# A change to a kernel

A Trainium2 kernel in Tile for eight cores. Each change is traced through the code before it is run; then its result is given, and at the end why.

## The inputs

From the reference program:

~~~python
D_MODEL = 2048
BATCH = 1
SEQ = 256
DEPTH = 2
CHUNK = 64
Q_BLOCK = 128
N_MIXERS = 2
N_ATTN_LAYERS = (DEPTH + 1) // 2
N_GDN_LAYERS = DEPTH // 2
RMS_EPS = 1e-6
DIFF_HEADS = D_MODEL // 256
DIFF_HEAD_DIM = 128
DIFF_QK_DIM = 2 * DIFF_HEADS * DIFF_HEAD_DIM
DIFF_V_DIM = DIFF_HEADS * 2 * DIFF_HEAD_DIM
LAMBDA_STD = 0.1
GDN_HEAD_DIM = 128
GDN_QK_HEADS = D_MODEL // 128
GDN_V_HEADS = 2 * GDN_QK_HEADS
GDN_REPEAT = GDN_V_HEADS // GDN_QK_HEADS
GDN_KEY_DIM = GDN_QK_HEADS * GDN_HEAD_DIM
GDN_VALUE_DIM = GDN_V_HEADS * GDN_HEAD_DIM
GDN_CONV = 4
GDN_IN_DIM = 2 * GDN_KEY_DIM + 2 * GDN_VALUE_DIM + 2 * GDN_V_HEADS
D_FF = ((8 * D_MODEL // 3 + 127) // 128) * 128
FFN_CONV = 3
kernel_name = 'hybrid_diffattn_gdn_convffn'
~~~

The reference program's inputs, by name, type and shape, before any split over the cores:

~~~text
x: bfloat16 [1, 256, 2048]
mixer_norm: bfloat16 [2, 2048]
ffn_norm: bfloat16 [2, 2048]
diff_w_qkv: bfloat16 [1, 2048, 6144]
diff_q_norm: bfloat16 [1, 128]
diff_k_norm: bfloat16 [1, 128]
diff_lambda_q1: bfloat16 [1, 128]
diff_lambda_k1: bfloat16 [1, 128]
diff_lambda_q2: bfloat16 [1, 128]
diff_lambda_k2: bfloat16 [1, 128]
diff_subln: bfloat16 [1, 256]
diff_w_o: bfloat16 [1, 2048, 2048]
gdn_w_in: bfloat16 [1, 2048, 12352]
gdn_conv_w: bfloat16 [1, 4, 8192]
gdn_A_log: bfloat16 [1, 32]
gdn_dt_bias: bfloat16 [1, 32]
gdn_norm: bfloat16 [1, 128]
gdn_w_out: bfloat16 [1, 4096, 2048]
ffn_w_up: bfloat16 [2, 2048, 11008]
ffn_conv_w: bfloat16 [2, 3, 11008]
ffn_conv_b: bfloat16 [2, 11008]
ffn_w_down: bfloat16 [2, 5504, 2048]
~~~

## The kernel

This version passes the check below. Parts that the changes do not touch are left out, as marked.

~~~python
import numpy as np
import ml_dtypes
from concourse import mybir
import concourse.bass as bass
A = mybir.AluOpType
F = mybir.ActivationFunctionType
BF = mybir.dt.bfloat16
FH = mybir.dt.float16
FP = mybir.dt.float32
X_ = mybir.AxisListType.X
AXES = ("core_a", "core_b", "hbm")
def input_shard_spec():
    return {
        "diff_w_o": (None, None, AXES),
        "ffn_w_down": (None, None, AXES),
        "gdn_w_out": (None, None, AXES),
        "ffn_norm": (None, AXES),
    }
def _consts():
    j = np.arange(128)[:, None]
    i = np.arange(128)[None, :]
    us = (j < i).astype(np.float32)
# ... lines 23 to 36 left out
def kernel(tc, ins, outs):
    nc = tc.nc
    V, S, T, P = nc.vector, nc.scalar, nc.tensor, nc.gpsimd
    GRP = [list(range(8))]
# ... lines 41 to 50 left out
    def nosync(a, b):
        tc.add_manual_dep(a.ins, b.ins.name,
                          mybir.DependencyInfo(mybir.DependencyClass.NoSync, mybir.DependencyReason.DATA), reason="order")
    def table(name):
        p = S.preload_act_table_set(name)
        for u in tab["users"]:
            nosync(p, u)
        tab["pre"], tab["users"] = p, []
    def tact(*a, **k):
        i = S.activation(*a, **k)
        nosync(i, tab["pre"])
        tab["users"].append(i)
        return i
    def wdma(o, i):
        d = nc.sync.dma_start(out=o, in_=i)
        if gate[0] is not None:
            tc.add_manual_dep(d.ins, gate[0].ins.name,
                              mybir.DependencyInfo(mybir.DependencyClass.Sync, mybir.DependencyReason.DATA),
                              reason="gate")
    with tc.sbuf_pool(name="sb", bufs=1) as pool, tc.psum_pool(name="pp", bufs=1) as pp:
        def sb(name, shape, dt=BF):
            return pool.tile(shape, dt, name=name)
        def mmb(name, shape=(128, 512), dt=FP):
            return pp.tile(list(shape), dt, name=name, tag="mm", bufs=6)
        def smb(name, shape=(128, 512), dt=FP):
            return pp.tile(list(shape), dt, name=name, tag="sm", bufs=2)
# ... lines 77 to 79 left out
        WZ = sb("WZ", [128, 16, 512])
        UP = sb("UP", [128, 16, 1392])
        DN = sb("DN", [128, 6, 8, 256])
        BIG = sb("BIG", [128, 6, 8, 256])
        XT = sb("XT", [128, 2, 8, 256])
        wqkv = B1[:].rearrange("p (k c) -> p k c", k=16)
        xnat = B3[:, 0:4096].rearrange("p (t c) -> p t c", t=2)
        h0 = B3[:, 4096:8192].bitcast(FH).rearrange("p (k t) -> p k t", k=16)
        cb = sb("cb", [128, 7 * 128])
        cf = sb("cf", [128, 3 * 128], FP)
        bias = sb("bias", [128, 384])
        identb, us, ui, m32, m32t, o64t, o128t = [cb[:, i * 128:(i + 1) * 128] for i in range(7)]
        identf, utri, onesf = [cf[:, i * 128:(i + 1) * 128] for i in range(3)]
        identh = sb("identh", [128, 128], FH)
        onesb = sb("onesb", [128, 2])
# ... lines 95 to 104 left out
        V0 = sb("V0", [16, 128])
        V1 = sb("V1", [15, 128])
        V2 = B2[0:16, 5120:5824]
        V3 = B2[0:4, 4096:5120]
# ... lines 109 to 116 left out
        for n in (1, 0, 2):
            for kg in range(4):
                ks = slice(kg * 4, kg * 4 + 4)
                wdma(wqkv[:, ks, n * 256:(n + 1) * 256], dq[:, ks, bass.ds(pid * 256 + n * 2048, 256)])
        nc.scalar.dma_start(out=V1[0:2, :], in_=rows(ins["diff_subln"][0]))
        nc.scalar.dma_start(out=V1[2:3, :], in_=ins["diff_q_norm"][:, :])
        nc.scalar.dma_start(out=V1[3:4, :], in_=ins["diff_k_norm"][:, :])
        nc.scalar.dma_start(out=bias[:], in_=biasd[bass.ds(pida, 1), :, :].rearrange("a p c -> (a p) c"))
        for n, nm in enumerate(("q1", "k1", "q2", "k2")):
            nc.gpsimd.dma_start(out=V1[4 + n:5 + n, :], in_=ins["diff_lambda_" + nm][:, :])
        nc.gpsimd.dma_start(out=V1[8:12, :], in_=ins["ffn_norm"].rearrange("l (j p) -> (l j) p", p=128))
        nc.gpsimd.dma_start(out=V1[12:14, :], in_=rows(ins["mixer_norm"][1, bass.ds(pidp * 256, 256)]))
        nc.gpsimd.dma_start(out=V1[14:15, :], in_=ins["gdn_norm"][:, :])
        nc.gpsimd.dma_start(out=cf[:], in_=cfd[:, :])
        nc.gpsimd.dma_start(out=cb[:, 128:896], in_=cbd[:, 128:896])
# ... lines 132 to 139 left out
            wdma(V3[:, 512:1024], ins["gdn_conv_w"][0][:, bass.ds(pid * 512 + 4096, 512)])
        wo = B2[:, 0:4096].rearrange("p (k c) -> p k c", k=16)
        wo_d = ins["diff_w_o"][0].rearrange("(k p) c -> p k c", p=128)
        for kg in range(2):
            wdma(wo[:, kg * 8:kg * 8 + 8, :], wo_d[:, kg * 8:kg * 8 + 8, :])
        def load_up(l, parts=((0, 0), (0, 1), (0, 2), (0, 3), (0, 4), (1, 0), (1, 1), (1, 2), (1, 3), (1, 4))):
            d = ins["ffn_w_up"][l].rearrange("(r j p) c -> j p r c", p=128, j=2)
            u = UP[:].rearrange("p (r j) c -> j p r c", j=2)
            for j, rg in parts:
                if rg == 4:
                    wdma(u[j][:, :, 688:752], d[j][:, :, bass.ds(pid * 688 + 6128, 64)])
                    continue
                rs = slice(rg * 2, rg * 2 + 2)
                wdma(u[j][:, rs, 0:688], d[j][:, rs, bass.ds(pid * 688, 688)])
                wdma(u[j][:, rs, 752:1392], d[j][:, rs, bass.ds(pid * 688 + 5504, 640)])
        def load_dn(l, pieces=(0, 1, 5, 2, 3, 4)):
            d = ins["ffn_w_down"][l].rearrange("(r q) c -> r q c", q=688)
            for t in pieces:
                if t == 5:
                    wdma(DN[16:64, 5, :, :], d[:, 640:688, :].rearrange("r p c -> p r c"))
                    continue
                for rg in range(2):
                    rs = slice(rg * 4, rg * 4 + 4)
                    wdma(DN[:, t, rs, :], d[rs, t * 128:(t + 1) * 128, :].rearrange("r p c -> p r c"))
        load_up(0, ((0, 0), (0, 1), (0, 2), (0, 3), (0, 4), (1, 0)))
        V.tensor_copy(identh[:], identb)
        C0 = sb("C0", [128, 16], FP)
        C1 = sb("C1", [128, 15], FP)
        ps = smb("psV0", (128, 512), BF)
        T.transpose(ps[:, 0:16], V0[:], identb[0:16, 0:16])
        V.tensor_copy(C0[:], ps[:, 0:16])
        msx = sb("msx", [128, 2], FP)
        junkb = BIG[:, 5].rearrange("p r c -> p (r c)")
        junk = sb("junk", [128, 256])
        dnf = DN[:, 2:6].rearrange("p a r c -> p (a r c)")
        dno = [0]
        def dsb(shape, dt=BF):
            n = int(np.prod(shape)) * (2 if dt == FP else 1)
            v = dnf[:, dno[0]:dno[0] + n]
            dno[0] += n
            if dt != BF:
                v = v.bitcast(dt)
            return v
        for k in range(16):
            pt = mmb("pt%d" % k, (128, 256), BF)
            for t in range(2):
                T.transpose(pt[:, t * 128:(t + 1) * 128], xnat[:, t, k * 128:(k + 1) * 128], identb)
            if k % 2 == 0:
                V.tensor_scalar(h0[:, k, :], pt[:], C0[:, k:k + 1], None, op0=A.mult)
            else:
                last_ev = S.activation(h0[:, k, :], pt[:], F.Copy, scale=C0[:, k:k + 1])
        for t in range(2):
            nosync(S.activation(junkb, xnat[:, t, :], F.Square, accum_out=msx[:, t:t + 1]), last_ev)
        mx = sb("mx", [128, 2], FP)
        V.tensor_scalar(mx[:], msx[:], 1.0 / 2048, 1e-6, op0=A.mult, op1=A.add)
# ... lines 195 to 197 left out
        V.tensor_scalar(emx[:], mx[:], 1e-6, None, op0=A.mult)
        tact(lx[:], mx[:], F.Ln)
        tact(rsx[:], lx[:], F.Exp, scale=-0.5)
        ssq = sb("ssq", [128, 2, 4], FP)
        rq = sb("rq", [128, 2, 4], FP)
        vt = dsb([512]).rearrange("p (a b) -> p a b", a=2)
        qn = dsb([1024], FH).rearrange("p (a b c) -> p a b c", a=2, b=4)
        qT = dsb([1024], FH).rearrange("p (a b) -> p a b", a=4)
        qgain = sb("qgain", [128, 1], FP)
        pqkv = {}
        for n in (1, 0, 2):
            pq = mmb("pq%d" % n)
            pqkv[n] = pq
            for k in range(16):
                for t in range(2):
                    T.matmul(pq[:, t * 256:(t + 1) * 256], h0[:, k, t * 128:(t + 1) * 128],
                             wqkv[:, k, n * 256:(n + 1) * 256], start=(k == 0 and t == 0), stop=(k == 15),
                             skip_group_check=True)
            if n == 1:
                ps = smb("psV1", (128, 512), BF)
                T.transpose(ps[:, 0:15], V1[:], identb[0:15, 0:15])
                V.tensor_copy(C1[:], ps[:, 0:15])
                V.tensor_scalar(qgain[:], C1[:, 2:3], 128.0 ** -0.5, None, op0=A.mult)
                lamp = sb("lamp", [128, 2], FP)
                V.tensor_tensor(lamp[:, 0:1], C1[:, 4:5], C1[:, 5:6], op=A.mult)
                V.tensor_tensor(lamp[:, 1:2], C1[:, 6:7], C1[:, 7:8], op=A.mult)
            if n == 2:
                psl = smb("psl")
                T.matmul(psl[:, 0:2], onesf, lamp[:], start=True, stop=True)
                continue
            for t in range(2):
                for m in range(2):
                    S.activation(junk[:, 0:128], pq[:, t * 256 + m * 128:t * 256 + (m + 1) * 128], F.Square,
                                 accum_out=ssq[:, t, n * 2 + m:n * 2 + m + 1])
            rr = rq[:, :, n * 2:n * 2 + 2]
            for t in range(2):
                V.tensor_scalar(rq[:, t, n * 2:n * 2 + 2], ssq[:, t, n * 2:n * 2 + 2], 1.0 / 128, emx[:, t:t + 1],
                                op0=A.mult, op1=A.add)
            tact(rr, rr, F.Ln)
            tact(rr, rr, F.Exp, scale=-0.5)
            for t in range(2):
                for m in range(2):
                    c = n * 2 + m
                    V.tensor_scalar(qn[:, t, c, :], pq[:, t * 256 + m * 128:t * 256 + (m + 1) * 128],
                                    rq[:, t, c:c + 1], None, op0=A.mult)
        for c in (2, 3, 0, 1):
            pt = mmb("ptq%d" % c, (128, 256), FH)
            for t in range(2):
                T.transpose(pt[:, t * 128:(t + 1) * 128], qn[:, t, c, :], identh[:])
            g_ = qgain[:] if c < 2 else C1[:, 3:4]
            if c % 2 == 0:
                V.tensor_scalar(qT[:, c, :], pt[:], g_, None, op0=A.mult)
            else:
                S.activation(qT[:, c, :], pt[:], F.Copy, scale=g_)
        lame = sb("lame", [128, 2], FP)
        tact(lame[:], psl[:, 0:2], F.Exp)
        nlam = sb("nlam", [128, 1], FP)
        V.tensor_tensor(nlam[:], lame[:, 1:2], lame[:, 0:1], op=A.subtract)
# ... lines 256 to 259 left out
        for s in range(2):
            psc = mmb("psc%d" % s)
            T.matmul(psc[:, 0:384], identb, bias[:], start=True, stop=False, skip_group_check=True)
            T.matmul(psc[:, 0:128], qT[:, s, 0:128], qT[:, 2 + s, 0:128], start=False, stop=False, skip_group_check=True)
            T.matmul(psc[:, 128:384], qT[:, s, 128:256], qT[:, 2 + s, 0:256], start=False, stop=True, skip_group_check=True)
            for qb, sl in ((0, slice(0, 128)), (1, slice(128, 384))):
                ix = qb * 2 + s
# ... lines 267 to 274 left out
        for qb, sl in ((0, slice(0, 128)), (1, slice(128, 384))):
            S.activation(pexp[:, 1, sl], pexp[:, 1, sl], F.Copy, scale=rl[:, qb * 2 + 1:qb * 2 + 2])
            lastc = V.scalar_tensor_tensor(aa[:, sl], pexp[:, 0, sl], rl[:, qb * 2:qb * 2 + 1], pexp[:, 1, sl], op0=A.mult, op1=A.add)
        for t in range(2):
            nosync(V.tensor_scalar(vt[:, t, :], pqkv[2][:, t * 256:(t + 1) * 256], rsx[:, t:t + 1], None, op0=A.mult), lastc)
        pat = mmb("pat", (128, 384), BF)
        for n in range(3):
            T.transpose(pat[:, n * 128:(n + 1) * 128], aa[:, n * 128:(n + 1) * 128], identb)
        V.tensor_copy(aT, pat[:])
        po = mmb("po")
# ... lines 285 to 291 left out
        tact(sso[:], sso[:], F.Ln)
        tact(sso[:], sso[:], F.Exp, scale=-0.5)
        on = dsb([512]).rearrange("p (a b) -> p a b", a=2)
        for t in range(2):
            if t == 0:
                V.tensor_scalar(on[:, t, :], po[:, t * 256:(t + 1) * 256], sso[:, t:t + 1], None, op0=A.mult)
            else:
                S.activation(on[:, t, :], po[:, t * 256:(t + 1) * 256], F.Copy, scale=sso[:, t:t + 1])
        oT = sb("oT", [128, 2, 256])
        with tc.collective(replica_groups=GRP, shared_outs=[BIG[:, 0], BIG[:, 1]], sems=2) as cc:
            for j in range(2):
                pt = mmb("pto%d" % j, (128, 256), BF)
                for t in range(2):
                    T.transpose(pt[:, t * 128:(t + 1) * 128], on[:, t, j * 128:(j + 1) * 128], identb)
                V.tensor_scalar(oT[:, j, :], pt[:], C1[:, j:j + 1], 0.8, op0=A.mult, op1=A.mult)
                cc.remote_dma_broadcast_einops(BIG[:, j], oT[:, j, :], remote_sem=cc.sems[j], repeat="R p f -> S p R f")
            for j in range(2):
                cc.wait_inc(cc.sems[j], 16, acquire=[BIG[:, j]])
        V.memset(DN[0:16, 5, :, :], 0.0)
        C2 = sb("C2", [128, 7, 16], FP)
        C3 = sb("C3", [128, 8, 4], FP)
        pc = smb("pc", (128, 512), BF)
        for n in range(7):
            lo = n * 128 if n < 5 else (624 if n == 5 else 560)
            w = 64 if n == 5 else 128
            T.transpose(pc[0:w, n * 16:(n + 1) * 16], V2[:, lo:lo + w], identb[0:16, 0:16])
        V.tensor_copy(C2[:, 0:5, :], pc[:, 0:80].rearrange("p (a b) -> p a b", b=16))
        V.tensor_copy(C2[0:64, 5, :], pc[0:64, 80:96])
        V.tensor_copy(C2[:, 6, :], pc[:, 96:112])
        pc3 = smb("pc3", (128, 512), BF)
        for n in range(8):
            T.transpose(pc3[:, n * 4:(n + 1) * 4], V3[:, n * 128:(n + 1) * 128], identb[0:4, 0:4])
        V.tensor_copy(C3[:], pc3[:, 0:32].rearrange("p (a b) -> p a b", b=4))
        wqk = B3[:].rearrange("p (k c) -> p k c", k=16)
# ... lines 326 to 329 left out
        def load_small():
            with nc.allow_non_contiguous_dma("gates"):
                wdma(wba[:, :, 0:4], win[:, :, bass.ds(pid * 4 + 12288, 4)])
                wdma(wba[:, :, 4:8], win[:, :, bass.ds(pid * 4 + 12320, 4)])
                wdma(adt[:, 0, :], ins["gdn_A_log"][0:1, bass.ds(pid * 4, 4)].partition_broadcast(128))
                wdma(adt[:, 1, :], ins["gdn_dt_bias"][0:1, bass.ds(pid * 4, 4)].partition_broadcast(128))
        def load_qk():
            for kg in range(4):
                ks = slice(kg * 4, kg * 4 + 4)
                for n in range(2):
                    wdma(wqk[:, ks, n * 256:(n + 1) * 256], win[:, ks, bass.ds(pid * 256 + n * 2048, 256)])
        def load_v(kgs=(0, 1, 2, 3)):
            for kg in kgs:
                ks = slice(kg * 4, kg * 4 + 4)
                wdma(wv[:, ks, :], win[:, ks, bass.ds(pid * 512 + 4096, 512)])
        def load_z():
            for kg in range(4):
                ks = slice(kg * 4, kg * 4 + 4)
                wdma(WZ[:, ks, :], win[:, ks, bass.ds(pid * 512 + 8192, 512)])
        def load_wout():
            for kg in range(4):
                wdma(wout[:, kg * 8:kg * 8 + 8, :], wout_d[:, kg * 8:kg * 8 + 8, :])
        def hook_a(i):
            gate[0] = i
            load_up(0, ((1, 1), (1, 2), (1, 3), (1, 4)))
        def hook_up0(i):
            gate[0] = i
            load_dn(0)
            load_small()
        def hook_b(i):
            gate[0] = i
            load_qk()
            load_v((0, 1))
        xo = sb("xo", [128, 2, 256], FP)
        xg = sb("xg", [128, 2, 256])
        xog = sb("xog", [128, 2, 256], FP)
        sq = sb("sq", [128, 2, 256])
        st = sb("st", [128, 2], FP)
        stall = sb("stall", [128, 8, 2], FP)
        stsum = sb("stsum", [128, 2], FP)
        rT = sb("rT", [128, 2], FP)
        rB = sb("rB", [128, 256], FP)
        def mix_down(nm, ktiles, gcol, first, early_a=None, early_b=None, hook=None):
            pst = smb("pst" + nm)
            pms = [mmb("pd%s%d" % (nm, m), (128, 256)) for m in range(2)]
            seen = [0, 0]
            tot = [sum(1 for q in ktiles if q[0] == m) for m in range(2)]
            with tc.collective(replica_groups=GRP, shared_outs=[XT[:, 0], XT[:, 1], stall[:]], sems=3) as cc:
                if first:
                    for m in range(2):
                        for t in range(2):
                            T.matmul(pms[m][:, t * 128:(t + 1) * 128], xown[:, t, m * 128:(m + 1) * 128], identb,
                                     start=(t == 0), stop=False, skip_group_check=True)
                def flush(m):
                    pm = pms[m]
                    if first:
                        V.tensor_scalar(xg[:, m, :], pm[:], gcol[m], None, op0=A.mult)
                    else:
                        V.scalar_tensor_tensor(xg[:, m, :], pm[:], gcol[m], xog[:, m, :], op0=A.mult, op1=A.add)
                    cc.remote_dma_broadcast_einops(XT[:, m], xg[:, m, :], remote_sem=cc.sems[m], repeat="R p f -> S p R f")
                    if first:
                        S.activation(xo[:, m, :], pm[:], F.Copy)
                    else:
                        V.tensor_tensor(xo[:, m, :], pm[:], xo[:, m, :], op=A.add)
                    S.activation(sq[:, m, :], xo[:, m, :], F.Square)
                for (m, w, a, ts_) in ktiles:
                    i_ = T.matmul(pms[m][:, ts_], w[:, m * 128:(m + 1) * 128], a, start=(seen[m] == 0 and not first),
                             stop=(seen[m] == tot[m] - 1), skip_group_check=True)
                    if hook and m == 0 and seen[m] == 0:
                        hook(i_)
                    seen[m] += 1
                    if seen[m] == tot[m]:
                        flush(m)
                cc.wait_inc(cc.sems[0], 16, acquire=[XT[:, 0]])
                if early_a:
                    early_a()
                for m in range(2):
                    for t in range(2):
                        T.matmul(pst[:, t:t + 1], sq[:, m, t * 128:(t + 1) * 128], onesb[:, 0:1],
                                 start=(m == 0 and t == 0), stop=(m == 1 and t == 1), skip_group_check=True)
                V.tensor_copy(st[:], pst[:, 0:2])
                cc.remote_dma_broadcast_einops(stall[:], st[:], remote_sem=cc.sems[2], repeat="R p f -> S p R f")
                if early_b:
                    early_b()
                cc.wait_inc(cc.sems[1], 16, acquire=[XT[:, 1]])
                cc.wait_inc(cc.sems[2], 16, acquire=[stall[:]])
        def next_xog(gcol):
            for m in range(2):
                S.activation(xog[:, m, :], xo[:, m, :], F.Copy, scale=gcol[m])
        def rstd_bcast(nm, hook=None):
            i_ = V.tensor_reduce(stsum[:], stall[:].rearrange("p r t -> p t r"), X_, A.add)
            if hook:
                hook(i_)
            V.tensor_scalar(stsum[:], stsum[:], 1.0 / 2048, 1e-6, op0=A.mult, op1=A.add)
            P.tensor_tensor(rT[:], stsum[:], nhalf[:, 0:2], op=A.pow)
            pr = smb("pr" + nm)
            for t in range(2):
                T.matmul(pr[:, t * 128:(t + 1) * 128], rT[:, t:t + 1].broadcast_to([128, 128]), identf,
                         start=(t == 0), stop=(t == 1), skip_group_check=True)
            S.activation(rB[:], pr[:, 0:256], F.Copy)
        ub = sb("ub", [128, 2, 2, 258], FH)
        tb = sb("tb", [128, 2, 2, 256], FH)
        tc1 = sb("tc1", [128, 2, 2, 256], FH)
        tc0 = sb("tc0", [128, 2, 2, 256], FH)
        V.memset(ub[:, :, :, 0:2], 0.0)
        act = sb("act", [128, 6, 256])
        sil = sb("sil", [128, 2, 256])
        class Up:
            def __init__(self, l, nm):
                self.l, self.nm = l, nm
                self.banks = None
            def run(self, t, j):
                if self.banks is None:
                    self.banks = {}
                if t not in self.banks:
                    self.banks[t] = mmb("up%s%d" % (self.nm, t))
                bank = self.banks[t]
                for r in range(8):
                    k = r * 2 + j
                    for s in range(2 if t < 5 else 1):
                        lh = UP[:, k, s * 752 + t * 128: s * 752 + (t + 1) * 128] if t < 5 else UP[:, k, 624:752]
                        i_ = T.matmul(bank[:, s * 256:(s + 1) * 256], lh, XT[:, j, r, :],
                                      start=(j == 0 and r == 0 and s == 0), stop=(j == 1 and r == 7),
                                      skip_group_check=True)
            def early_a(self):
                self.run(5, 0)
                self.run(0, 0)
            def early_b(self):
                for t in range(1, 4):
                    self.run(t, 0)
            def finish(self, hook=None):
                l = self.l
                order = [0, 1, 5, 2, 3, 4]
                with tc.collective(replica_groups=GRP,
                                   shared_outs=[BIG[:, t] if t < 5 else BIG[0:64, t] for t in range(6)], sems=6) as cc:
                    for n, t in enumerate(order):
                        if n == 4:
                            self.run(4, 0)
                        self.run(t, 1)
                        if n == 0:
                            rstd_bcast(self.nm, hook)
                        self.evac(t, n % 2, cc)
                    for t in order:
                        cc.wait_inc(cc.sems[t], 16, acquire=[BIG[:, t] if t < 5 else BIG[0:64, t]])
            def evac(self, t, z, cc):
                l, bank = self.l, self.banks[t]
                u, a2, a1, a0 = ub[:, z], tb[:, z], tc1[:, z], tc0[:, z]
                if t < 5:
                    V.tensor_tensor(u[:, :, 2:258], bank[:].rearrange("p (s c) -> p s c", s=2),
                                    rB[:].unsqueeze(1).broadcast_to([128, 2, 256]), op=A.mult)
                    for s in (1, 0):
                        col = lambda i: C2[:, t, s * 8 + i:s * 8 + i + 1]
                        S.activation(a2[:, s], u[:, s, 2:258], F.Identity, scale=col(l * 3 + 2), bias=col(6 + l))
                        S.activation(a1[:, s], u[:, s, 1:257], F.Copy, scale=col(l * 3 + 1))
                        V.tensor_scalar(a0[:, s], u[:, s, 0:256], col(l * 3), None, op0=A.mult)
                    V.tensor_tensor(a2, a2, a0, op=A.add)
                    V.tensor_tensor(a2, a2, a1, op=A.add)
                    tact(sil[:, z, :], a2[:, 1], F.Silu)
                    V.tensor_tensor(act[:, t, :], sil[:, z, :], a2[:, 0], op=A.mult)
                    cc.remote_dma_broadcast_einops(BIG[:, t], act[:, t, :], remote_sem=cc.sems[t], repeat="R p f -> S p R f")
                else:
                    V.tensor_tensor(u[:, 0, 2:258], bank[:, 0:256], rB[:], op=A.mult)
                    for s in (1, 0):
                        p_ = slice(s * 64, s * 64 + 64)
                        col = lambda i: C2[p_, 5 + s, s * 8 + i:s * 8 + i + 1]
                        S.activation(a2[p_, 0], u[p_, 0, 2:258], F.Identity, scale=col(l * 3 + 2), bias=col(6 + l))
                        V.tensor_scalar(a1[p_, 0], u[p_, 0, 1:257], col(l * 3 + 1), None, op0=A.mult)
                        V.tensor_scalar(a0[p_, 0], u[p_, 0, 0:256], col(l * 3), None, op0=A.mult)
                    V.tensor_tensor(a2[:, 0], a2[:, 0], a0[:, 0], op=A.add)
                    V.tensor_tensor(a2[:, 0], a2[:, 0], a1[:, 0], op=A.add)
                    tact(sil[0:64, z, :], a2[64:128, 0], F.Silu)
                    V.tensor_tensor(act[0:64, t, :], sil[0:64, z, :], a2[0:64, 0], op=A.mult)
                    cc.remote_dma_broadcast_einops(BIG[0:64, t], act[0:64, t, :], remote_sem=cc.sems[t], repeat="R p f -> S p R f")
        def dn_tiles():
            r_ = []
            for t in (0, 1, 5, 2, 3, 4):
                for r in range(8):
                    sl = slice(0, 128) if t < 5 else slice(0, 64)
                    r_.append((DN[sl, t, r, :], BIG[sl, t, r, :]))
            return r_
        ALL = slice(0, 256)
        def dn_seq():
            ts_ = dn_tiles()
            return [(m, w, a, ALL) for m in range(2) for (w, a) in ts_]
        g1 = [C1[:, 12:13], C1[:, 13:14]]
        g2 = [C1[:, 10:11], C1[:, 11:12]]
        up0 = Up(0, "f0")
        table("silu_and_others")
        mix_down("a", [(m, wo[:, r * 2 + j, :], BIG[:, j, r, :], ALL) for m in range(2) for j in range(2) for r in range(8)],
                 [C1[:, 8:9], C1[:, 9:10]], True, up0.early_a, up0.early_b, hook_a)
        up0.finish(hook_up0)
        next_xog(g1)
        korder = [r * 2 + j for j in range(2) for r in range(8)]
        xk = lambda k: XT[:, k % 2, k // 2, :]
        pair = {}
        def pairmm(nm, w, c0, js):
            if nm not in pair:
                pair[nm] = mmb("pp" + nm)
            pm = pair[nm]
            for j in js:
                for r in range(8):
                    for s_ in range(2):
                        i_ = T.matmul(pm[:, s_ * 256:(s_ + 1) * 256], w[:, r * 2 + j, c0 + s_ * 128:c0 + (s_ + 1) * 128],
                                      XT[:, j, r, :], start=(j == 0 and r == 0 and s_ == 0), stop=(j == 1 and r == 7),
                                      skip_group_check=True)
            return i_
        mix_down("b", dn_seq(), g1, False,
                 lambda: pairmm("k", wqk, 256, [0]), lambda: pairmm("q", wqk, 0, [0]), hook_b)
        pg = smb("pg")
        for n, k in enumerate(korder):
            for t in range(2):
                T.matmul(pg[:, t * 8:(t + 1) * 8], xk(k)[:, t * 128:(t + 1) * 128], wba[:, k, :],
                         start=(n == 0 and t == 0), stop=(n == 15), skip_group_check=True)
        pairmm("k", wqk, 256, [1])
        def hook_g(i):
            gate[0] = i
            load_v((2, 3))
            load_z()
            load_wout()
            load_up(1)
            load_dn(1)
        rstd_bcast("g", hook_g)
        pairmm("q", wqk, 0, [1])
        table("natural_log_exp_and_others")
        bgf = BIG[:].rearrange("p a r c -> p (a r c)")
        De = bgf[:, 0:3072].bitcast(FP).rearrange("p (a b) -> p a b", a=4)
        mats = [bgf[:, 3072 + i * 1024: 4096 + i * 1024].rearrange("p (m c) -> p m c", m=8) for i in range(8)]
        b3o = [0]
        def gsb(*shape):
            n = int(np.prod(shape))
            v = B3[:, b3o[0]:b3o[0] + n]
            b3o[0] += n
            if len(shape) == 2:
                return v.rearrange("p (a b) -> p a b", a=shape[0])
            return v.rearrange("p (a b c) -> p a b c", a=shape[0], b=shape[1])
        gu = sb("gu", [128, 2, 260], FH)
        V.memset(gu[:, :, 0:3], 0.0)
# ... lines 567 to 572 left out
        KK = gsb(2, 384)
        QK = gsb(2, 384)
        KD = gsb(4, 128)
        QD = gsb(4, 384)
# ... lines 577 to 579 left out
        N_, NT = mats[0], mats[1]
        def conv_pre(pm, n):
            V.tensor_tensor(gu[:, :, 3:259], pm[:].rearrange("p (s c) -> p s c", s=2),
                            rB[:].unsqueeze(1).broadcast_to([128, 2, 256]), op=A.mult)
            a3, a2, a1, a0 = tb[:, 0], tc1[:, 0], tb[:, 1], tc1[:, 1]
            for s_ in range(2):
                S.activation(a3[:, s_], gu[:, s_, 3:259], F.Copy, scale=C3[:, n + s_, 3:4])
                V.tensor_scalar(a1[:, s_], gu[:, s_, 1:257], C3[:, n + s_, 1:2], None, op0=A.mult)
                S.activation(a2[:, s_], gu[:, s_, 2:258], F.Copy, scale=C3[:, n + s_, 2:3])
                V.tensor_scalar(a0[:, s_], gu[:, s_, 0:256], C3[:, n + s_, 0:1], None, op0=A.mult)
            V.tensor_tensor(a1, a1, a0, op=A.add)
            V.tensor_tensor(a3, a3, a2, op=A.add)
            V.tensor_tensor(tc0[:, (n // 2) % 2], a3, a1, op=A.add)
            return tc0[:, (n // 2) % 2]
        gy = sb("gy", [128, 2, 8], FP)
# ... lines 595 to 601 left out
        tact(ea[:], adt[:, 0, :], F.Exp)
        tact(ge[:], ge[:], F.Exp, scale=-1.0)
        V.tensor_scalar(gy[:, :, 4:8], gy[:, :, 4:8], 0.0, None, op0=A.max)
        V.tensor_scalar(ea[:], ea[:], -1.0, None, op0=A.mult)
# ... lines 606 to 612 left out
        pG = smb("pG")
        T.matmul(pG[:, 0:4], utri, gs[:, 0, :], start=True, stop=True, skip_group_check=True)
        T.matmul(pG[:, 4:8], utri, gs[:, 1, :], start=False, stop=False, skip_group_check=True)
        T.matmul(pG[:, 4:8], onesf, gs[:, 0, :], start=False, stop=True, skip_group_check=True)
        Gt = sb("Gt", [128, 2, 4], FP)
        V.tensor_copy(Gt[:], pG[:, 0:8].rearrange("p (a b) -> p a b", b=4))
        ck = conv_pre(pair["k"], 2)
        pairmm("v0", wv, 0, [0])
        for hp in range(2):
            pb = mmb("pGb%d" % hp)
            for hh in range(2):
# ... lines 624 to 626 left out
                o = hh * 256
                T.matmul(pb[:, o:o + 256], gb0, cf[:, 128:384], start=(hh == 0), stop=False, skip_group_check=True)
                T.matmul(pb[:, o + 128:o + 256], gb1, utri, start=False, stop=True, skip_group_check=True)
                V.tensor_scalar(De[:, h, 0:256], pb[:, o:o + 256], Gt[:, 0, h:h + 1], 0.0, op0=A.subtract, op1=A.min)
                V.tensor_scalar(De[:, h, 256:384], pb[:, o + 128:o + 256], Gt[:, 1, h:h + 1], 0.0, op0=A.subtract, op1=A.min)
# ... lines 632 to 635 left out
        def qk_fin(c, n):
            tact(qk[:, n:n + 2, :], c, F.Silu)
            V.tensor_tensor(gsq[:], qk[:, n:n + 2, :], qk[:, n:n + 2, :], op=A.mult)
        def qk_stat(n):
            for s_ in range(2):
                for t in range(2):
                    T.matmul(pls[:, t * 4 + n + s_:t * 4 + n + s_ + 1], gsq[:, s_, t * 128:(t + 1) * 128], onesb[:, 0:1],
                             start=(n == 2 and s_ == 0 and t == 0), stop=(n == 0 and s_ == 1 and t == 1), skip_group_check=True)
        qk_fin(ck, 2)
        pairmm("v0", wv, 0, [1])
# ... lines 646 to 678 left out
                def f_(w_=w_, k2=k2):
                    if w_ == 0 and k2 == 0:
                        pair["v1"] = mmb("ppv1")
                    j, pm = w_, pair["v1"]
                    for s_ in range(2):
                        T.matmul(pm[:, s_ * 256:(s_ + 1) * 256], wv[:, k2 * 2 + j, 256 + s_ * 128:256 + (s_ + 1) * 128],
                                 XT[:, j, k2, :], start=(j == 0 and k2 == 0 and s_ == 0), stop=(j == 1 and k2 == 7),
                                 skip_group_check=True)
                fillers.append(f_)
        def v_fin(p):
            c = conv_pre(pair["v%d" % p], 4 + 2 * p)
            tact(vv[:, 2 * p:2 * p + 2, :], c, F.Silu)
        def v_tr(p):
            pt = smb("ptv%d" % p, (128, 512), BF)
            for s_ in range(2):
                for t in range(2):
                    T.transpose(pt[:, (t * 2 + s_) * 128:(t * 2 + s_ + 1) * 128], vv[:, 2 * p + s_, t * 128:(t + 1) * 128], identb)
            for t in range(2):
                V.tensor_scalar(vs[:, t, 2 * p:2 * p + 2, :], pt[:, t * 256:(t + 1) * 256].rearrange("p (a b) -> p a b", a=2),
                                ri[:, t, p:p + 1], None, op0=A.mult)
# ... lines 699 to 701 left out
                def f_(t=t, n=n, k=k):
                    if n == 0:
                        zb.append(mmb("pz%d" % t))
                    T.matmul(zb[t][:], xk(k)[:, t * 128:(t + 1) * 128], WZ[:, k, :], start=(n == 0), stop=(n == 15))
                    if n == 15:
                        tact(zz[:, t, :], zb[t][:], F.Silu, scale=rT[:, t:t + 1])
                zfill.append(f_)
        def fill(n, q_):
            for _ in range(min(n, len(q_))):
                q_.pop(0)()
# ... lines 712 to 720 left out
        V.tensor_tensor(Xa[0], N_, bc(m32), op=A.mult)
        S.activation(NT, pnt[:].rearrange("p (m c) -> p m c", m=8), F.Copy)
        V.tensor_tensor(XTa[0], NT, bc(m32t), op=A.mult)
        V.tensor_tensor(Sa, Xa[0], bc(identb), op=A.add)
        cnt = [0]
        def mm8(lhs, rhs, evac, nf=0, q_=None):
            for g in range(2):
                cnt[0] += 1
                pm = mmb("nw%d" % cnt[0])
                for m in range(4):
                    T.matmul(pm[:, m * 128:(m + 1) * 128], lhs[:, g * 4 + m, :], rhs[:, g * 4 + m, :], start=True, stop=True)
                evac(g, pm[:].rearrange("p (m c) -> p m c", m=4))
        def cp(dst):
            return lambda g, p: S.activation(dst[:, g * 4:g * 4 + 4, :], p, F.Copy)
        def cpv(dst):
            return lambda g, p: V.tensor_copy(dst[:, g * 4:g * 4 + 4, :], p)
        def acc(dst, src, op=A.add):
            return lambda g, p: V.tensor_tensor(dst[:, g * 4:g * 4 + 4, :], src[:, g * 4:g * 4 + 4, :], p, op=op)
# ... lines 739 to 741 left out
        for rnd in range(4):
# ... lines 743 to 748 left out
            if rnd == 0:
# ... lines 750 to 752 left out
                for hq in range(2):
# ... lines 754 to 756 left out
                    V.tensor_tensor(QK[:, hq, 0:128], pk[:, 0:128], ui, op=A.mult)
                    S.activation(QK[:, hq, 128:256], pk[:, 128:256], F.Copy)
                    V.tensor_tensor(QK[:, hq, 256:384], pk[:, 256:384], ui, op=A.mult)
                V.tensor_tensor(ri[:], ls[:, :, 2:4], lr[:, :, 2:4], op=A.mult)
# ... lines 761 to 767 left out
        for m in range(8):
            T.transpose(pst_[:, m * 128:(m + 1) * 128], Sa[:, m, :], identb)
        S.activation(STa, pst_[:].rearrange("p (m c) -> p m c", m=8), F.Copy)
        v_fin(1)
        NO, E = Xa[0], XTa[0]
        NO2, E2 = NT, XTa[1]
        V.tensor_tensor(NO, NT, bc(o64t), op=A.mult)
        V.tensor_tensor(NO2, NT, bc(o128t), op=A.mult)
# ... lines 776 to 791 left out
        TT = D2
        fill(4, zfill)
        hs = lambda p, h: p[:, h * 128:(h + 1) * 128]
        def scale_u(b, pw):
            for h in range(4):
                if h % 2 == 0:
                    V.tensor_scalar(uu[:, b, h, :], hs(pw, h), cj[:, b, h:h + 1], None, op0=A.mult)
                else:
                    S.activation(uu[:, b, h, :], hs(pw, h), F.Copy, scale=cj[:, b, h:h + 1])
        pw = mmb("pw0")
        for h in range(4):
# ... lines 803 to 826 left out
        def out_norm(t):
            for h in range(4):
                S.activation(junk[:, 0:128], hs(po_[t], h), F.Square, accum_out=so[:, t, h:h + 1])
            V.tensor_tensor(of[:, t, :], q3[:, t, :], so[:, t, :], op=A.mult)
            V.tensor_scalar(of[:, t, :], of[:, t, :], 1e-6, None, op0=A.add)
            P.tensor_tensor(of[:, t, :], of[:, t, :], nhalf[:, 0:4], op=A.pow)
            V.tensor_tensor(of[:, t, :], of[:, t, :], q2[:, t, :], op=A.mult)
        BG = BIG[:].rearrange("p a r c -> p (a r c)")[:, 0:8192].rearrange("p (t r f) -> p t r f", t=2, r=8)
        with tc.collective(replica_groups=GRP, shared_outs=[BG[:, t] for t in range(2)], sems=2) as cc:
            def out_send(t):
                pt = smb("ptog%d" % t, (128, 512), BF)
                for h in range(4):
                    V.scalar_tensor_tensor(og[:, t, h, :], hs(po_[t], h), of[:, t, h:h + 1], hs(zz[:, t], h), op0=A.mult, op1=A.mult)
                for h in range(4):
                    T.transpose(hs(pt, h), og[:, t, h, :], identb)
                V.tensor_scalar(ogT[:, t, :], pt[:], C1[:, 14:15], None, op0=A.mult)
                cc.remote_dma_broadcast_einops(BG[:, t], ogT[:, t, :], remote_sem=cc.sems[t], repeat="R p f -> S p R f")
            out_norm(0)
            fill(99, zfill)
            for h in range(4):
                T.matmul(hs(po_[1], h), QD[:, h, 128:256], uu[:, 0, h, :], start=True, stop=False)
                T.matmul(hs(po_[1], h), QD[:, h, 256:384], uu[:, 1, h, :], start=False, stop=True)
            out_send(0)
            out_norm(1)
            out_send(1)
            for t in range(2):
                cc.wait_inc(cc.sems[t], 16, acquire=[BG[:, t]])
        up1 = Up(1, "f1")
        next_xog(g2)
        mix_down("c", [(m, wout[:, r * 4 + h, :], BG[:, t, r, h * 128:(h + 1) * 128], slice(t * 128, (t + 1) * 128))
                       for t in range(2) for m in range(2) for r in range(8) for h in range(4)],
                 g2, False, up1.early_a, up1.early_b)
        up1.finish()
        yo = sb("yo", [128, 2, 256])
        yall = XT[:].rearrange("p a r c -> p a (r c)").rearrange("p a (r c) -> p a r c", r=8)
        tiles = dn_tiles()
        with tc.collective(replica_groups=GRP, shared_outs=[XT[:, 0], XT[:, 1]], sems=2) as cc:
            for t in range(2):
                pm = mmb("py%d" % t, (128, 256))
                for m in range(2):
                    T.matmul(pm[:, m * 128:(m + 1) * 128], xo[:, m, t * 128:(t + 1) * 128], identf,
                             start=(m == 0), stop=False, skip_group_check=True)
                for i, (w, a) in enumerate(tiles):
                    T.matmul(pm[:], a[:, t * 128:(t + 1) * 128], w, start=False, stop=(i == len(tiles) - 1),
                             skip_group_check=True)
                V.tensor_copy(yo[:, t, :], pm[:])
                cc.remote_dma_broadcast_einops(XT[:, t], yo[:, t, :], remote_sem=cc.sems[t], repeat="R p f -> S p R f")
            for t in range(2):
                cc.wait_inc(cc.sems[t], 16, acquire=[XT[:, t]])
        for t in range(2):
            nc.sync.dma_start(out=out[0, t * 128:(t + 1) * 128, :], in_=XT[:, t].rearrange("p r c -> p (r c)"))
~~~

## The check

Each version is built for the chip and then run in the instruction-level simulator with its race detector on. The run must end, and the outputs must be finite and agree with the reference within bounds. A version can fail by a data race, a semaphore race, a deadlock, NaN or inf, wrong values, a read of memory that it has not written, or a refusal by the build. The simulator fills memory that was never written with NaN and refuses most reads of bytes that still belong to an earlier tile. Tile gives a tile its slot at its first write; tiles of one tag take their slots in the order in which the code first writes them, while other ready work may be reordered; a deadlock over slots is found when the kernel is built.

## Change 1, to the kernel above

~~~diff
--- before.py
+++ after.py
@@ -152,7 +152,7 @@
                 rs = slice(rg * 2, rg * 2 + 2)
                 wdma(u[j][:, rs, 0:688], d[j][:, rs, bass.ds(pid * 688, 688)])
                 wdma(u[j][:, rs, 752:1392], d[j][:, rs, bass.ds(pid * 688 + 5504, 640)])
-        def load_dn(l, pieces=(0, 1, 5, 2, 3, 4)):
+        def load_dn(l, pieces=(0, 1, 2, 3, 4, 5)):
             d = ins["ffn_w_down"][l].rearrange("(r q) c -> r q c", q=688)
             for t in pieces:
                 if t == 5:
@@ -210,12 +210,12 @@
             pqkv[n] = pq
             for k in range(16):
                 for t in range(2):
-                    T.matmul(pq[:, t * 256:(t + 1) * 256], h0[:, k, t * 128:(t + 1) * 128],
-                             wqkv[:, k, n * 256:(n + 1) * 256], start=(k == 0 and t == 0), stop=(k == 15),
-                             skip_group_check=True)
+                    lastm = T.matmul(pq[:, t * 256:(t + 1) * 256], h0[:, k, t * 128:(t + 1) * 128],
+                                     wqkv[:, k, n * 256:(n + 1) * 256], start=(k == 0 and t == 0), stop=(k == 15),
+                                     skip_group_check=True)
             if n == 1:
                 ps = smb("psV1", (128, 512), BF)
-                T.transpose(ps[:, 0:15], V1[:], identb[0:15, 0:15])
+                nosync(T.transpose(ps[:, 0:15], V1[:], identb[0:15, 0:15]), lastm)
                 V.tensor_copy(C1[:], ps[:, 0:15])
                 V.tensor_scalar(qgain[:], C1[:, 2:3], 128.0 ** -0.5, None, op0=A.mult)
                 lamp = sb("lamp", [128, 2], FP)
@@ -223,7 +223,7 @@
                 V.tensor_tensor(lamp[:, 1:2], C1[:, 6:7], C1[:, 7:8], op=A.mult)
             if n == 2:
                 psl = smb("psl")
-                T.matmul(psl[:, 0:2], onesf, lamp[:], start=True, stop=True)
+                nosync(T.matmul(psl[:, 0:2], onesf, lamp[:], start=True, stop=True), lastm)
                 continue
             for t in range(2):
                 for m in range(2):
@@ -351,9 +351,10 @@
                 wdma(wout[:, kg * 8:kg * 8 + 8, :], wout_d[:, kg * 8:kg * 8 + 8, :])
         def hook_a(i):
             gate[0] = i
-            load_up(0, ((1, 1), (1, 2), (1, 3), (1, 4)))
+            load_up(0, ((1, 1), (1, 2)))
         def hook_up0(i):
             gate[0] = i
+            load_up(0, ((1, 3), (1, 4)))
             load_dn(0)
             load_small()
         def hook_b(i):
@@ -416,12 +417,13 @@
         def next_xog(gcol):
             for m in range(2):
                 S.activation(xog[:, m, :], xo[:, m, :], F.Copy, scale=gcol[m])
-        def rstd_bcast(nm, hook=None):
+        def rstd_tok(hook=None):
             i_ = V.tensor_reduce(stsum[:], stall[:].rearrange("p r t -> p t r"), X_, A.add)
             if hook:
                 hook(i_)
             V.tensor_scalar(stsum[:], stsum[:], 1.0 / 2048, 1e-6, op0=A.mult, op1=A.add)
             P.tensor_tensor(rT[:], stsum[:], nhalf[:, 0:2], op=A.pow)
+        def rstd_row(nm):
             pr = smb("pr" + nm)
             for t in range(2):
                 T.matmul(pr[:, t * 128:(t + 1) * 128], rT[:, t:t + 1].broadcast_to([128, 128]), identf,
@@ -452,25 +454,24 @@
                                       start=(j == 0 and r == 0 and s == 0), stop=(j == 1 and r == 7),
                                       skip_group_check=True)
             def early_a(self):
-                self.run(5, 0)
                 self.run(0, 0)
             def early_b(self):
-                for t in range(1, 4):
+                for t in range(1, 6):
                     self.run(t, 0)
             def finish(self, hook=None):
-                l = self.l
-                order = [0, 1, 5, 2, 3, 4]
                 with tc.collective(replica_groups=GRP,
                                    shared_outs=[BIG[:, t] if t < 5 else BIG[0:64, t] for t in range(6)], sems=6) as cc:
-                    for n, t in enumerate(order):
-                        if n == 4:
-                            self.run(4, 0)
+                    for t in range(6):
+                        if t == 0:
+                            rstd_tok(hook)
                         self.run(t, 1)
-                        if n == 0:
-                            rstd_bcast(self.nm, hook)
-                        self.evac(t, n % 2, cc)
-                    for t in order:
-                        cc.wait_inc(cc.sems[t], 16, acquire=[BIG[:, t] if t < 5 else BIG[0:64, t]])
+                        if t == 0:
+                            rstd_row(self.nm)
+                        self.evac(t, t % 2, cc)
+                        if t >= 2:
+                            cc.wait_inc(cc.sems[t - 2], 16, acquire=[BIG[:, t - 2]])
+                    cc.wait_inc(cc.sems[4], 16, acquire=[BIG[:, 4]])
+                    cc.wait_inc(cc.sems[5], 16, acquire=[BIG[0:64, 5]])
             def evac(self, t, z, cc):
                 l, bank = self.l, self.banks[t]
                 u, a2, a1, a0 = ub[:, z], tb[:, z], tc1[:, z], tc0[:, z]
@@ -480,8 +481,12 @@
                     for s in (1, 0):
                         col = lambda i: C2[:, t, s * 8 + i:s * 8 + i + 1]
                         S.activation(a2[:, s], u[:, s, 2:258], F.Identity, scale=col(l * 3 + 2), bias=col(6 + l))
-                        S.activation(a1[:, s], u[:, s, 1:257], F.Copy, scale=col(l * 3 + 1))
-                        V.tensor_scalar(a0[:, s], u[:, s, 0:256], col(l * 3), None, op0=A.mult)
+                        if s == 1:
+                            S.activation(a1[:, s], u[:, s, 1:257], F.Copy, scale=col(l * 3 + 1))
+                            V.tensor_scalar(a0[:, s], u[:, s, 0:256], col(l * 3), None, op0=A.mult)
+                        else:
+                            V.tensor_scalar(a1[:, s], u[:, s, 1:257], col(l * 3 + 1), None, op0=A.mult)
+                            P.tensor_scalar(a0[:, s], u[:, s, 0:256], col(l * 3), None, op0=A.mult)
                     V.tensor_tensor(a2, a2, a0, op=A.add)
                     V.tensor_tensor(a2, a2, a1, op=A.add)
                     tact(sil[:, z, :], a2[:, 1], F.Silu)
@@ -502,7 +507,7 @@
                     cc.remote_dma_broadcast_einops(BIG[0:64, t], act[0:64, t, :], remote_sem=cc.sems[t], repeat="R p f -> S p R f")
         def dn_tiles():
             r_ = []
-            for t in (0, 1, 5, 2, 3, 4):
+            for t in range(6):
                 for r in range(8):
                     sl = slice(0, 128) if t < 5 else slice(0, 64)
                     r_.append((DN[sl, t, r, :], BIG[sl, t, r, :]))
@@ -511,6 +516,8 @@
         def dn_seq():
             ts_ = dn_tiles()
             return [(m, w, a, ALL) for m in range(2) for (w, a) in ts_]
+        man = tc.manual_schedule(engines={mybir.EngineType.PE})
+        man.__enter__()
         g1 = [C1[:, 12:13], C1[:, 13:14]]
         g2 = [C1[:, 10:11], C1[:, 11:12]]
         up0 = Up(0, "f0")
@@ -535,6 +542,7 @@
             return i_
         mix_down("b", dn_seq(), g1, False,
                  lambda: pairmm("k", wqk, 256, [0]), lambda: pairmm("q", wqk, 0, [0]), hook_b)
+        man.__exit__(None, None, None)
         pg = smb("pg")
         for n, k in enumerate(korder):
             for t in range(2):
@@ -548,7 +556,8 @@
             load_wout()
             load_up(1)
             load_dn(1)
-        rstd_bcast("g", hook_g)
+        rstd_tok(hook_g)
+        rstd_row("g")
         pairmm("q", wqk, 0, [1])
         table("natural_log_exp_and_others")
         bgf = BIG[:].rearrange("p a r c -> p (a r c)")
@@ -851,6 +860,8 @@
             out_send(1)
             for t in range(2):
                 cc.wait_inc(cc.sems[t], 16, acquire=[BG[:, t]])
+        man = tc.manual_schedule(engines={mybir.EngineType.PE})
+        man.__enter__()
         up1 = Up(1, "f1")
         next_xog(g2)
         mix_down("c", [(m, wout[:, r * 4 + h, :], BG[:, t, r, h * 128:(h + 1) * 128], slice(t * 128, (t + 1) * 128))
@@ -875,3 +886,4 @@
                 cc.wait_inc(cc.sems[t], 16, acquire=[XT[:, t]])
         for t in range(2):
             nc.sync.dma_start(out=out[0, t * 128:(t + 1) * 128, :], in_=XT[:, t].rearrange("p r c -> p (r c)"))
+        man.__exit__(None, None, None)
~~~

### Trace

1. The hunks, in order.
 - `load_dn` default order becomes 0 to 5; buffer DN.
 - `lastm` names the QKV matmuls; `nosync` places psV1's transpose and psl's matmul after it (tag "sm").
 - UP parts (1,3) and (1,4) move from `hook_a` to `hook_up0`.
 - `rstd_bcast` splits into `rstd_tok` (stsum, rT) and `rstd_row` (an "sm" bank, rB).
 - `early_a` runs tile 0; `early_b` runs tiles 1 to 5, so six "mm" banks are open; `finish` uses order 0 to 5, with `rstd_tok` first and waits interleaved.
 - `evac`, s=0: a1 goes to VectorE, a0 to GpSimd.
 - `dn_tiles` order becomes 0 to 5.
 - `manual_schedule` on PE brackets two regions.
 - "g" calls both rstd halves.

2. DN order. `load_dn` still covers t = 0..4 with two row groups each, and t=5 writes `DN[16:64, 5, :, :]`. `V.memset(DN[0:16, 5, :, :], 0.0)` supplies partitions 0 to 15. `dn_tiles` reads 0:64 of tile 5 and 0:128 of the others, 48 pairs in all. DN[:,2:6] also held attention scratch through `dsb`; piece 2 is now third instead of fourth, but the load remains traced after those readers, so the overlap remains a tracked dependency. A sum over 48 pairs does not depend on the order beyond rounding. The weight and activation in a pair use the same t.

3. The new nosync edges. In `nosync(a, b)` the first argument comes after the second: `nosync(p, u)` puts a table load after the users of the table before it. Thus psV1's transpose follows the n=1 matmul with k=15, t=1, which does not depend on it. psl's matmul needs `lamp`, built after n=1, and follows the n=2 matmul. The n=2 matmuls need only h0, wqkv and a slot, not psl. No edge points backward, and "sm" first writes stay psV0, psV1, psl.

4. Does moving the UP load leave a reader ahead of its writer? `run(0,1)` reads k = 1, 3, ..., 15. Part (1,0) loads r 0,1; (1,1) r 2,3; (1,2) r 4,5; (1,3) r 6,7, so k=13 and 15 come from the moved part. Part (1,4) supplies columns 688:752, read by tile 5 and, as the tail of lane s=0, by the tile 5 slice 624:752. In the old `finish`, `rstd_bcast` came after `run(t, 1)`, which would have placed these loads too late. The new loop has `rstd_tok(hook)` before `self.run(t, 1)` at t=0, so the writes are traced first. `early_a` and `early_b` use j=0 only, whose five parts load at the start. For layer 1, `hook_g` loads all ten parts.

5. Can the moved gate form a cycle? The loads wait for `V.tensor_reduce(stsum...)`, which waits for stall on `cc.sems[2]`. Stall needs the sq matmuls and st, all before `finish`; none needs j=1 parts of UP. `run(0,1)` then waits for the loads. Later gated loads on the sync queue follow the same reduce. The chain runs one way.

6. The split. rT is written by GpSimd's pow in `rstd_tok` and read by `rstd_row`; nhalf and stsum are SBUF operands. `rstd_row` runs at t=0 before `evac(0)`, so rB exists before the first multiply. The "g" use calls both before `pairmm("q", wqk, 0, [1])`, as the single function did. `self.l` is read inside `evac`, so the removed local is not missed.

7. PSUM slots. "mm" has 6 and "sm" 2, each [128,512] fp32 being 2 KiB, so all 8 banks are taken. In mix "a", pda0 and pda1 hold two. Tiles 0 to 3 can fill the other four; tiles 4 and 5 need the pda banks. Is their release behind those matmuls? `flush(m)` reads pm for xg and xo, and both flushes are traced in the ktiles loop, before `early_a`. These reads need only the mix matmuls. So bank 4 and bank 5 are granted while nothing waits on them. In `finish`, `rstd_row` takes an "sm" slot, pst having been read by `V.tensor_copy(st[:], pst[:, 0:2])`. Mix "b" gets its two banks when evacs 0 and 1 are done. Mix "c" repeats this with pdc0 and pdc1; flush(0) and flush(1) precede `early_a`, though its t-outer order closes both only in the second t.

8. Accumulation groups. For each t the j=0 half opens with start at r=0, s=0, and j=1 closes at r=7. Lane s=1 first writes with start False onto columns whose bits that start cleared; the Trainium skill's PSUM page says such a write overwrites. Six groups lie in six different banks, so no start touches another group's bits. Between halves only other banks are written.

9. PE order in the manual regions. For "a": identity and wo matmuls, flushes, tile 0, sq sums, tiles 1 to 5, then j=1 halves with `rstd_row` after the first. A cross-engine wait must not lead to a later PE instruction. `run(0,0)` waits for XT[:,0], sent by flush(0) on every core. The stall broadcast needs the sq sums, already ahead. `run(0,1)` needs XT[:,1], sent by flush(1). `rstd_row` needs rT, which needs stall only. In "b", `early_a` needs wqk, gated on the first mix matmul, itself earlier. The second region ends after the yo matmuls; no later PE consumer feeds back. How the builder implements the bracket is not shown, but the printed order has no cycle.

10. Interleaved waits. At t=2 the wait is for sems[0], at t=3 sems[1], t=4 sems[2], t=5 sems[3]; then sems[4] and sems[5]: six waits, each 16, each on its own semaphore. Does the wait precede its own send? `evac(t-2)` was traced two trips earlier. If a wait holds GpSimd, its next `P.tensor_scalar` is delayed, but peers' sends of t-2 need no product of tile t+1. The t=5 acquisition names `BIG[0:64, 5]`, matching its send. The next reads of BIG are mix "b", after all six.

11. The GpSimd multiply. Its input is `u[:, s, 0:256]` in ub, output tc0, scalar C2: all SBUF, so the skill's ban on GpSimd in PSUM is not met. For t<5 lane s=1 is written by VectorE and lane 0 by GpSimd; the following `V.tensor_tensor(a2, a2, a0, op=A.add)` reads both and Tile orders it after both. The z buffers alternate 0,1,0,1,0,1, so reuse two tiles later carries a tracked wait. Columns 0:2 of ub stay zero from the memset. Moving a1 to VectorE changes engine only; the fp16 read at column 1 is element-aligned.

12. No fault was found. The riskiest new access is `run(0,1)` reading the late UP parts, closed by `rstd_tok(hook)` now standing before `self.run(t, 1)`; next is the six-bank demand, closed by both `flush` calls preceding `early_a`. The remaining doubt is the manual schedule's interaction with slots and collectives. The forecast is a pass.

Verdict before the run: it passes the check (chance of passing: 82 in 100).

### Result

The version passed the check.

## Why change 1 passed

A near version read memory that it had not written, or went out of bounds:

~~~text
concourse.bass_interp.WorkerFailure: Worker process crashed during simulation: 1 (exit code 1), 3 (exit code 1), 4 (exit code 1), 5 (exit code 1), 6 (exit code 1), 7 (exit code 1), 8 (exit code 1)
Worker 1 raised RuntimeError: Attempt to read data for sbuf tensor UP_110 (id: 10) accessed memory that's uninitialized
(The other workers' errors are in this exception's `raised`, and on stderr.)
~~~

From that version to this one:

~~~diff
--- before.py
+++ after.py
@@ -418,5 +418,5 @@
             for m in range(2):
                 S.activation(xog[:, m, :], xo[:, m, :], F.Copy, scale=gcol[m])
-        def rstd_bcast(nm, hook=None):
+        def rstd_tok(hook=None):
             i_ = V.tensor_reduce(stsum[:], stall[:].rearrange("p r t -> p t r"), X_, A.add)
             if hook:
@@ -424,4 +424,5 @@
             V.tensor_scalar(stsum[:], stsum[:], 1.0 / 2048, 1e-6, op0=A.mult, op1=A.add)
             P.tensor_tensor(rT[:], stsum[:], nhalf[:, 0:2], op=A.pow)
+        def rstd_row(nm):
             pr = smb("pr" + nm)
             for t in range(2):
@@ -462,7 +463,9 @@
                                    shared_outs=[BIG[:, t] if t < 5 else BIG[0:64, t] for t in range(6)], sems=6) as cc:
                     for t in range(6):
+                        if t == 0:
+                            rstd_tok(hook)
                         self.run(t, 1)
                         if t == 0:
-                            rstd_bcast(self.nm, hook)
+                            rstd_row(self.nm)
                         self.evac(t, t % 2, cc)
                         if t >= 2:
@@ -554,5 +557,6 @@
             load_up(1)
             load_dn(1)
-        rstd_bcast("g", hook_g)
+        rstd_tok(hook_g)
+        rstd_row("g")
         pairmm("q", wqk, 0, [1])
         table("natural_log_exp_and_others")
~~~

The riskiest place is UP. The change moves `load_up(0, ((1, 3), (1, 4)))` from `hook_a` to `hook_up0`, and that hook fires only inside the rstd code. `run(0, 1)` reads `UP[:, k, ...]` for k = 1, 3, ..., 15; r = 6 and 7 give k = 13 and 15, which part (1,3) writes. Part (1,4) writes columns 688:752, which `run(5, 1)` reads.

Tile orders a read after a write only when the write is traced first. The printed order and the near run both fit that. In this version `rstd_tok(hook)` stands before `self.run(t, 1)` at t = 0, so the loads are traced first and the matmuls wait for them.

The near version called `rstd_bcast(self.nm, hook)` after `self.run(t, 1)`. There `run(0, 1)` was traced with no earlier writer of k = 13 and 15, and the worker stopped with "sbuf tensor UP_110 (id: 10) accessed memory that's uninitialized". The message names UP but not the instruction; in the printed code `run(0, 1)` holds the only read of UP that is traced before its write.

The original kernel had the same late call, yet there `hook_a`, fired in `mix_down`, loaded all of the j = 1 parts except (1,0), which was loaded at the start. The new gate closes no cycle: the reduce needs only `stall`.

On a chip. No chip run of this version is shown, and a pass in the simulator leaves that open.

The trace in hindsight. The forecast was right. Step 4 decided it: it found that k = 13 and 15 come from the moved part and that `rstd_tok(hook)` precedes `run(0,1)`; it also named the old position as too late, which the near run shows.

Step 4 is false in "columns 688:752, read by tile 5 and, as the tail of lane s=0, by the tile 5 slice 624:752": tile 5 reads 624:752 once, and its columns 688:752, loaded from `pid * 688 + 6128` (5504 + 624), are the tail of lane s=1, not of lane s=0. Columns 752 on hold the rest of lane s=1, and no other tile reads 688:752.

Step 10's "If a wait holds GpSimd" is moot: `cc.wait_inc` by default executes nothing and holds no engine. The pass settles the doubt about the manual schedule and slots for this build.

To carry over. When a load moves into a later hook, list which slices each matmul reads and check that the hook call is traced before the first of those reads, since a write traced afterwards protects nothing.
